# A change to a kernel

A Trainium2 kernel in raw Bass. Each change is traced through the code before it is run; then its result is given, and at the end why.

## The inputs

From the reference program:

~~~python
D_MODEL = 1024
BATCH = 1
SEQ = 128
DEPTH = 1
DEC_BATCH = 1
DEC_SEQ = 128
PAST_LEN = 128
GRID_W = 64
EPS = 1e-6
SSM_WIDTH = D_MODEL // 2
SSM_GROUP = 16
SSM_GROUPS = SSM_WIDTH // SSM_GROUP
SSM_STATE = 64
MLA_HEADS = 8
QK_NOPE = 64
QK_ROPE = 32
V_DIM = 64
Q_RANK = 384
KV_RANK = 256
MLA_WIDTH = MLA_HEADS * V_DIM
MIX_WIDTH = SSM_WIDTH + MLA_WIDTH
IN_WIDTH = SSM_WIDTH + Q_RANK + KV_RANK + QK_ROPE
IN_SPLITS = (SSM_WIDTH, SSM_WIDTH + Q_RANK, SSM_WIDTH + Q_RANK + KV_RANK)
ROPE_BASE = 10000.0
Q_BLOCK = 128
N_KEYS = 128
N_EXPERTS = N_KEYS * N_KEYS
PEER_HEADS = 8
PEER_TOPK = 16
KEY_DIM = 128
TOKEN_BLOCK = 128
kernel_name = "hymba_s5_mla_peer_prefix_dit"
F32 = jnp.float32
~~~

The reference program's inputs, by name, type and shape:

~~~text
x_prompt: float32 [1, 128, 1024]
x_sample: float32 [1, 128, 1024]
c: float32 [1, 1024]
cache_ckv: float32 [1, 1, 128, 256]
cache_krope: float32 [1, 1, 128, 32]
state_ssm: float32 [1, 1, 2, 2, 32, 64]
c_ctx: float32 [1024]
w_mod: float32 [1, 1024, 6144]
b_mod: float32 [1, 6144]
norm1: float32 [1, 1024]
w_in: float32 [1, 1024, 1184]
ssm_lam_re: float32 [1, 2, 32, 64]
ssm_lam_im: float32 [1, 2, 32, 64]
ssm_log_dt: float32 [1, 2, 32]
ssm_b_re: float32 [1, 2, 32, 64, 16]
ssm_b_im: float32 [1, 2, 32, 64, 16]
ssm_c_re: float32 [1, 2, 32, 16, 64]
ssm_c_im: float32 [1, 2, 32, 16, 64]
ssm_d: float32 [1, 512]
w_glu: float32 [1, 512, 512]
q_norm: float32 [1, 384]
w_uq: float32 [1, 384, 768]
kv_norm: float32 [1, 256]
w_uk: float32 [1, 256, 512]
w_uv: float32 [1, 256, 512]
w_out: float32 [1, 1024, 1024]
norm2: float32 [1, 1024]
w_query: float32 [1, 1024, 2048]
sub_keys: float32 [1, 8, 2, 128, 128]
u_table: float32 [1, 16384, 1024]
v_table: float32 [1, 16384, 1024]
final_norm: float32 [1024]
~~~

## The kernel

This version passes the check below. Parts that the changes do not touch are left out, as marked.

~~~python
import math
from contextlib import ExitStack
import numpy as np
import concourse.bass as bass
from concourse import mybir
F32 = mybir.dt.float32
U32 = mybir.dt.uint32
ALU = mybir.AluOpType
ACT = mybir.ActivationFunctionType
AX = mybir.AxisListType
P = 128
G = 2
D = 1024
KD = D // P
EPS = 1e-6
SSM = 512
# ... lines 17 to 19 left out
NC = SSM // P
# ... lines 21 to 25 left out
QKV = QR + ROPE + KVR
# ... lines 27 to 29 left out
PH, TOPK, NKEYS = 8, 16, 128
HI = PH * 2
PICKS = PH * TOPK
BATCH = 4
NB = PICKS // BATCH
NU = G * NB
DEEP = 12
SLOTS = 16
UNITS = 8
# ... lines 39 to 44 left out
LOW = -3.0e38
# ... lines 46 to 50 left out
PAGES += [(f"mod1.{k}", 1 + k % 3) for k in range(1, 8)] + [("glu", 3), ("out0.1", 1)]
PAGES += [("mod2a.0", 15), ("out1.1", 14), ("out0.0", 2), ("mod2a.1", 8), ("out1.0", 13), ("mod2a.2", 9), ("mod2a.3", 15), ("query0.0", 8), ("query0.1", 9)]
PAGES += [(f"mod2b.{i}", (15, 3)[i % 2]) for i in range(4)]
PAGES += [("query1.0", LATE2), ("query1.1", LATE), ("query2.0", 1), ("query2.1", 14), ("query3.0", 8), ("query3.1", 9)]
# ... lines 55 to 66 stand in the diff
        if pick in arriving:
            queue.insert(0, (arriving[pick], None))
        page_, prior = queue.pop(0)
        rows.append(page_)
# ... lines 71 to 73 left out
        if pick - 2 in ADDED:
            queue.append((rows[pick - 2], pick - 2))
        if pick not in ADDED and (page_ != 15 or pick >= 45):
            queue.append((page_, pick))
    return rows, before, uses
ADDED = [2, 5, 9, 13] + list(range(41, 96, 4))
# ... lines 80 to 103 left out
    for name, bank in order:
# ... lines 105 to 110 left out
def layer(nc, x_prompt, x_sample, consts_in, powers_in, w_mod01, w_mod2, b_mod, w_in_u, w_in_qkv, bmat, cmat,
# ... lines 112 to 115 left out
    ROW, ROW_BEFORE, ROW_USE = row_plan()
    with ExitStack() as ctx:
        def sb(name, shape, dt=F32):
            return ctx.enter_context(nc.sbuf_tensor(name, shape, dt))
        def sem(name):
            return ctx.enter_context(nc.semaphore(name))
# ... lines 122 to 128 left out
        mem = sb("mem", [P, MEM])
# ... lines 130 to 134 left out
        hT = sb("hT", [P, KD, G * P])
        mixT = hT
        modrow = sb("modrow", [P, 3, 512])
        brow = sb("brow", [P, 512])
        scol = sb("scol", [P, KD, 32])
        krope = sb("krope", [P, 3, ROPE])
        cqT1 = sb("cqT1", [P, QR])
        ones0 = sb("ones0", [P, 2 * SL])
# ... lines 143 to 149 stand in the diff
            cut[name] = consts[:, at:at + n]
            at += n
        ccol = cut["ccol"].rearrange("p (k g) -> p k g", k=KD)
        lam_sb, dcol, n1col, n2col, qncol, kvcol = (cut[k] for k in ("lam", "dcol", "n1col", "n2col", "qncol", "kvcol"))
# ... lines 154 to 159 left out
        def part(n):
            o[0] += n
            return small[:, o[0] - n:o[0]]
        msx, rstd = part(2), part(2)
        ms_a, rstd_a = part(4), part(4)
        ms_2, rstd_2 = part(2), part(2)
        ms_f, rstd_f = part(2), part(2)
        rad4 = part(DT)
        hlast = part(2 * DT)
        pair_sel = part(4)
        acol, bcol = part(G * KD).rearrange("p (g k) -> p g k", g=G), part(G * KD).rearrange("p (g k) -> p g k", g=G)
        mx, nb, rs, rr = part(8), part(8), part(8), part(8)
        dots, gel, wts = part(SLOTS), part(SLOTS), part(SLOTS)
        krt = part(2 * ROPE).rearrange("p (i a d) -> p i a d", i=2, a=1)
        ssum, rsum = part(2), part(2)
# ... lines 175 to 180 stand in the diff
            o[0] += n
            return mem[:, o[0] - n:o[0]]
        tops = part(64).rearrange("p (i n) -> p i n", i=4)
        topi = part(64).bitcast(U32).rearrange("p (i n) -> p i n", i=4)
        topf = part(64).rearrange("p (i n) -> p i n", i=4)
        best = part(UP).rearrange("p (a n) -> p a n", a=2)
        pos = part(UP).bitcast(U32).rearrange("p (a n) -> p a n", a=2)
# ... lines 188 to 255 left out
        side = modrow[:, 0:3:2, :]
        g2b = late[:, 2048:4096].rearrange("p (g n) -> p g n", g=G)
        fnb, out2 = late[:, 4096:5120], late[:, 5120:6144]
# ... lines 259 to 267 left out
        def row_of(pick):
            return page(ROW[pick])
        filled = [sem(f"bank{b}_filled") for b in range(8)]
        emptied = [sem(f"bank{b}_emptied") for b in range(8)]
        landed = {p: sem(f"page{p}_landed") for p in (0, 1, 2, 3, 4, 5, 6, 7, 8, 9, 13, 14, 15, LATE, LATE2)}
        uq_tail_in = sem("uq_tail_in")
        mod_used = sem("mod_used")
        consts_here, powers_in_, x_in, b_in, c_in, brow_in, late_in = (
            sem(n) for n in ("consts_here", "powers_here", "x_in", "b_in", "c_in", "brow_in", "late_in"))
        kvb_in, keys_in, fn_in, cache_in = (sem(n) for n in ("kvb_in", "keys_in", "fn_in", "cache_in"))
        act_step, dve_step, pool_step, pool_set = sem("act_step"), sem("dve_step"), sem("pool_step"), sem("pool_set")
        silu_ready, dt_ready, lrp_ready, mag_ready, arg_ready, sine_ready, coef_used = (
            sem(n) for n in ("silu_ready", "dt_ready", "lrp_ready", "mag_ready", "arg_ready", "sine_ready", "coef_used"))
        angle_ready, tab_ready, xpow_ready, x0_ready, lag0_ready, ypow_ready = (
            sem(n) for n in ("angle_ready", "tab_ready", "xpow_ready", "x0_ready", "lag0_ready", "ypow_ready"))
        sqx_ready, rstdx_ready, xn_ready = sem("sqx_ready"), sem("rstdx_ready"), sem("xn_ready")
        cols_ready, forward_done, ones_ready, h0_ready = sem("cols_ready"), sem("forward_done"), sem("ones_ready"), sem("h0_ready")
        x0_zeroed = sem("x0_zeroed")
        sqa_ready, rstda_ready, latent_ready, ckv_ready, krope_ready = (
            sem(n) for n in ("sqa_ready", "rstda_ready", "latent_ready", "ckv_ready", "krope_ready"))
        dec_ready, bu_ready, bu_used, prod_ready, v_ready, g_ready, qd_ready, qp_ready, last_ready = (
            sem(n) for n in ("dec_ready", "bu_ready", "bu_used", "prod_ready", "v_ready", "g_ready",
                             "qd_ready", "qp_ready", "last_ready"))
        sum_ready, out_used, cols2_ready, rootd_ready = (sem(n) for n in ("sum_ready", "out_used", "cols2_ready", "rootd_ready"))
        qkv_used, first_ready = sem("qkv_used"), sem("first_ready")
        ut_in, toep_in = ([sem(f"{n}_in{c}") for c in range(NC)] for n in ("ut", "toep"))
        y_ready, ysb_ready, ysh_ready, y_read, yg_ready, ygh_ready, ssm_ready = (
            sem(n) for n in ("y_ready", "ysb_ready", "ysh_ready", "y_read", "yg_ready", "ygh_ready", "ssm_ready"))
        q_ready, k_ready, nb_ready, exp_ready, rr_ready, probs_ready = (
            sem(n) for n in ("q_ready", "k_ready", "nb_ready", "exp_ready", "rr_ready", "probs_ready"))
        g1_ready, sq2_ready, rstd2_ready, h2_ready, g2_ready = (
            sem(n) for n in ("g1_ready", "sq2_ready", "rstd2_ready", "h2_ready", "g2_ready"))
        scores_ready, best_ready, gexp_ready, idx_ready, gates_ready = (
            sem(n) for n in ("scores_ready", "best_ready", "gexp_ready", "idx_ready", "gates_ready"))
        row_landed = {p: sem(f"row{p}_landed") for p in sorted(set(ROW))}
        dots_ready, gel_ready, wts_ready, diag_ready, row_free, row_added = (
# ... lines 304 to 309 stand in the diff
        def wait_filled(eng, name):
            b, n = plan[name]
            eng.wait_ge(filled[b], n)
        def wait_emptied(eng, name):
            b, n = plan[name]
            eng.wait_ge(emptied[b], n)
        def empties(ins, name):
            ins.then_inc(emptied[plan[name][0]], 1)
        def page_at(name):
            return PAGES[ORDER[name]][1]
        def weight(name, cols, k):
            return page(page_at(name))[:, 0:k * cols].rearrange("p (k n) -> p k n", k=k)
# ... lines 322 to 341 left out
        def _(sp):
            def wait_used(name):
                if name in MOD:
                    sp.wait_ge(mod_used, MOD.index(name) + 1)
                else:
                    wait_filled(sp, LAST_USE[name])
            def load(name):
                n, at_ = ORDER[name], page_at(name)
                prior = [p for p, where in PAGES[:n] if where == at_]
                if prior:
                    wait_used(prior[-1])
                src = SRC[name]
                sp.dma_start(page(at_)[:, 0:src.shape[1]], src).then_inc(landed[at_], 16)
            def inputs_to_chunks(c):
                wait_emptied(sp, f"u_{c}")
                for j in range(4):
                    sp.dma_start(ut[:, c, j, :], us[32 * j:32 * j + 32, :, c, :]).then_inc(ut_in[c], 16)
            def kernel_windows(c):
                wait_emptied(sp, "K")
                for j in range(4):
                    rows = kern[32 * j:32 * j + 32, c, :]
                    windows = bass.AP(rows.tensor, rows.offset, [list(rows.ap[0]), [SP_, STEP], [1, STEP * SP_]])
                    sp.dma_start(toep[:, c, j, :], windows).then_inc(toep_in[c], 16)
            sp.dma_start(consts[:, :], consts_in).then_inc(consts_here, 16)
            sp.dma_start(powers.rearrange("p a k -> p (a k)"), powers_in).then_inc(powers_in_, 16)
            sp.dma_start(bm.rearrange("p r a q -> p (r a q)"), bmat).then_inc(b_in, 16)
            for k in range(2):
                load(f"mod0.{k}")
            sp.dma_start(x[:, 0, :], x_prompt).then_inc(x_in, 16)
            sp.dma_start(x[:, 1, :], x_sample).then_inc(x_in, 16)
            for k in range(2, 6):
                load(f"mod0.{k}")
            sp.wait_ge(pool_set, 1)
            sp.dma_start(brow[0:12, :], b_mod).then_inc(brow_in, 16)
            load("mod0.6")
            load("mod0.7")
            sp.dma_start(cm.rearrange("p r a q -> p (r a q)"), cmat).then_inc(c_in, 16)
            load("in_u.0")
            load("in_u.1")
            sp.dma_start(krope[:, 1, :], cache_krope).then_inc(late_in, 16)
            wait_filled(sp, "xT_0_1")
            sp.dma_start(kvb, kv_norm.to_broadcast([P, KVR])).then_inc(kvb_in, 16)
# ... lines 384 to 388 left out
            load("mod1.2")
            sp.wait_ge(coef_used, 1)
            load("uq")
            sp.dma_start(page(0)[:, 1344:1728], w_uq[:, 1920:2304]).then_inc(uq_tail_in, 16)
            load("ukv")
            load("mod1.3")
            for c in range(NC):
# ... lines 396 to 409 stand in the diff
            sp.dma_start(att[1].ckvn[:, 0, :], cache_ckv).then_inc(cache_in, 16)
            load("mod2b.0")
            load("mod2b.1")
            load("query1.0")
            load("mod2b.2")
            sp.wait_ge(sq2_ready, 1)
            load("query1.1")
            load("mod2b.3")
            for n in range(ORDER["query2.0"], len(PAGES)):
# ... lines 419 to 427 stand in the diff
        @block.tensor
        def _(pe):
            def start(name):
                b, n = plan[name]
                if n > 1:
                    pe.wait_ge(emptied[b], n - 1)
                return psum[:, b, :]
            def finish(ins, name):
                ins.then_inc(filled[plan[name][0]], 1)
            def arrived(name):
                at_ = page_at(name)
                pe.wait_ge(landed[at_], 16 * sum(where == at_ for _, where in PAGES[:ORDER[name] + 1]))
# ... lines 440 to 444 left out
            def quad_step(q, k):
                name = f"mq{q}"
                out = start(name) if k == 0 else bank(name)
                arrived(f"mod{q}.{k}")
                w = weight(f"mod{q}.{k}", 512, 4)
                for j in range(4):
                    mm = pe.matmul(out[32 * j:32 * j + 32, :], scol[:, k, :], w[:, j, :], start=k == 0, stop=k == KD - 1,
                                   tile_position=(0, 32 * j))
                if k < KD - 1:
                    mm.then_inc(mod_used, 1)
                else:
                    finish(mm, name)
                    wait_filled(pe, name)
                    pe.sem_inc(mod_used, 1)
                if k == (KD - 3, 0)[q]:
                    bias(q, range(4))
# ... lines 461 to 520 left out
            def kernels():
                pe.wait_ge(x0_ready, 8)
                pe.wait_ge(lag0_ready, 2)
                pe.wait_ge(ypow_ready, 2)
                out = start("K")
                for c in range(NC):
                    for d, at_, lo, hi in ((0, 3, 0, 4), (1, 0, 2, 6)):
                        for r in range(2):
                            for j in range(4):
                                a, o_ = 8 * c + 4 * d + j, 112 * c + SP_ * at_
                                mm = pe.matmul(out[32 * j:32 * j + 32, o_:o_ + SP_ * (hi - lo)], x0[:, a, r, :],
                                               ypow[:, r, a, lo:hi, :].rearrange("p k q -> p (k q)"),
                                               start=c == 0 and d == 0 and r == 0, stop=c == NC - 1 and d == 1 and r == 1,
                                               tile_position=(0, 32 * j), skip_group_check=True)
                finish(mm, "K")
# ... lines 536 to 561 left out
            def y_carried(u, d):
                if d:
                    pe.wait_ge(forward_done, u + 1)
                else:
                    pe.wait_ge(sum_ready, 2 * u + 2)
                out = psum[:, 4 + u % 2, :]
                for j in range(4):
                    a = 4 * d + j
                    for r in range(2):
                        for e in range(2):
                            es, hs = side_of(e), side_of(e ^ d)
                            mm = pe.matmul(out[es, 64 * j:64 * j + 64], ypow[hs, r, 8 * u + a, 1:5, :].rearrange("p k q -> p (k q)"),
                                           chunks(view(u, r)[hs, a, :, 0:CHUNKS], d),
                                           start=False, stop=j == 3 and d == 1 and r == 1, tile_position=(hs.start, es.start))
                mm.then_inc(y_ready if d else forward_done, 1)
# ... lines 577 to 584 left out
            def latents(g, ks):
                if ks[0] == 0:
                    start(f"cq_{g}")
                    start(f"kv_{g}")
                out, out2_ = bank(f"cq_{g}"), bank(f"kv_{g}")
                for k in ks:
                    arrived(f"qkv.{k // 3}")
                    w = page(page_at(f"qkv.{k // 3}"))[:, QKV * (k % 3):QKV * (k % 3) + QKV]
                    mm = pe.matmul(out[:, 0:QR + ROPE], hT[:, k, P * g:P * g + P], w[:, 0:QR + ROPE], start=k == 0, stop=k == KD - 1)
                    if k == KD - 1:
                        finish(mm, f"cq_{g}")
                    mm = pe.matmul(out2_[:, 0:KVR], hT[:, k, P * g:P * g + P], w[:, QR + ROPE:QKV], start=k == 0, stop=k == KD - 1)
                    if k == KD - 1:
                        finish(mm, f"kv_{g}")
                    elif g and k % 3 == 2:
                        mm.then_inc(qkv_used, 1)
            def latents_turned(g):
                pe.wait_ge(latent_ready, g + 1)
                if g:
                    pe.wait_ge(cache_in, 16)
                a = att[g]
                transposes(f"cqT_{g}", [a.cqn[:, P * k:P * k + P] for k in range(3)])
                transposes(f"ckvT_{g}", [a.ckvn[:, b, P * k:P * k + P] for b in range(a.blocks) for k in range(2)])
            def attention_queries(g, q):
                wait_emptied(pe, f"cqT_{g}")
                arrived("uq")
                out = start(f"q_{g}_{q}")
                for k in range(3):
                    if q == 1 and k == 2:
                        pe.wait_ge(uq_tail_in, 16)
                        w = page(0)[:, 1344:1728]
                    else:
                        w = page(page_at("uq"))[:, 384 * (3 * q + k):384 * (3 * q + k) + 384]
                    mm = pe.matmul(out[:, 0:384], att[g].cqT[:, k, :], w, start=k == 0, stop=k == 2)
                finish(mm, f"q_{g}_{q}")
            def attention_keys(g, b, kinds):
                wait_emptied(pe, f"ckvT_{g}")
                arrived("ukv")
                w = weight("ukv", 512, 4)
                for m, kind in enumerate("kv"):
                    if kind in kinds:
                        out = start(f"{kind}{att[g].b0 + b}")
                        for k in range(2):
                            mm = pe.matmul(out, att[g].ckvT[:, b, k, :], w[:, 2 * m + k, :], start=k == 0, stop=k == 1)
                        finish(mm, f"{kind}{att[g].b0 + b}")
# ... lines 630 to 639 left out
            def attention_scores(g, q):
                a = att[g]
                first = a.per * q // 4
                wait_emptied(pe, f"qT_{g}_{first}")
                for b in range(a.blocks):
                    wait_emptied(pe, f"kT_{a.b0 + b}_{first}")
# ... lines 646 to 711 left out
            def queries(g, n, i):
                if i == 0:
                    for q in range(2):
                        wait_emptied(pe, f"h2T_{g}_{q}")
                    start(f"qry_{g}_{n}")
                mm = query_part(f"qry_{g}_{n}", g, n, i)
                if i == 3:
                    finish(mm, f"qry_{g}_{n}")
            def first_queries():
                name = "qry_0_0a"
                out = start(name)
                for q in range(2):
                    wait_emptied(pe, f"h2T_0_{q}")
                    arrived(f"query0.{q}")
                    w = weight(f"query0.{q}", 512, 4)
                    for i in range(2):
                        for k in range(4):
# ... lines 729 to 734 stand in the diff
                finish(query_part("qry_0_0b", 0, 0, 3), "qry_0_0b")
            def score_parts(name, n, parts):
                pe.wait_ge(keys_in, 16)
                out = start(name)
                for i in parts:
                    mm = pe.matmul(out[:, P * i:P * i + P], qryT[:, i, :], keys_sb[:, 4 * n + i, :], start=True, stop=True)
                finish(mm, name)
# ... lines 742 to 746 left out
                score_parts(f"sc_0_0{'ab'[half]}", 0, range(2 * half, 2 * half + 2))
            def accumulate(pick):
                g, first, last = pick // PICKS, pick % PICKS == 0, pick % PICKS == PICKS - 1
                if first:
# ... lines 751 to 760 stand in the diff
                elif g == 0:
                    wait_filled(pe, "acc_0_1")
                    pe.sem_inc(row_free, 1)
            pe.wait_ge(consts_here, 16)
            pe.wait_ge(silu_ready, 1)
            for k in range(6):
                quad_step(0, k)
# ... lines 768 to 779 left out
            input_projection(0)
            input_projection(1)
            input_projection(2)
            s5_in(0)
# ... lines 784 to 827 stand in the diff
            probs_turned(0, 1)
            wait_emptied(pe, "mq1")
            for half in range(2):
                spread_row("g1", 0, half)
# ... lines 832 to 849 left out
            pe.wait_ge(y_read, NC)
# ... lines 851 to 864 left out
            for pick in range(PICKS * G):
# ... lines 866 to 892 left out
                        out_projection(1, 0, range(4, 6))
                elif pick == 41:
                    out_projection(1, 0, range(6, 8), last=True)
# ... lines 896 to 902 stand in the diff
                    scores(0, 2)
                elif pick == 53:
                    normed_turned(1, 1)
                elif pick in (55, 56):
                    turned_back(1, pick - 55)
                elif pick in (57, 58, 59, 60):
                    queries(1, 0, pick - 57)
# ... lines 910 to 934 left out
        def _(act):
            n = [0]
            def step(ins):
                n[0] += 1
                ins.then_inc(act_step, 1)
                act.wait_ge(act_step, n[0])
# ... lines 941 to 948 left out
            def decays(u):
                if u >= 2:
                    act.wait_ge(g_ready, 2 * (u - 1))
                for a in range(8):
                    act.activation(dec[:, u % 2, a, :], ones0[:, :], ACT.Copy, scale=rad4[:, 8 * u + a:8 * u + a + 1]).then_inc(dec_ready, 1)
# ... lines 954 to 971 left out
            def latent_squares(g):
                for i, (name, width) in enumerate(((f"cq_{g}", QR), (f"kv_{g}", KVR))):
                    wait_filled(act, name)
                    act.activation(att[g].cqn[:, 0:width] if i == 0 else att[g].ckvn[:, g, :], bank(name)[:, 0:width], ACT.Square,
                                   accum_out=ms_a[:, 2 * g + i:2 * g + i + 1]).then_inc(sqa_ready, 1)
                act.copy(krope[:, 2 * g, :], bank(f"cq_{g}")[:, QR:QR + ROPE]).then_inc(krope_ready, 1)
            def latents_scaled(g):
# ... lines 979 to 983 left out
                empties(act.activation(a.ckvn[:, g, :], bank(f"kv_{g}")[:, 0:KVR], ACT.Copy,
                                       scale=rstd_a[:, 2 * g + 1:2 * g + 2]), f"kv_{g}")
# ... lines 986 to 1049 left out
            def y_evac(u):
                act.wait_ge(y_ready, u + 1)
# ... lines 1052 to 1056 left out
            def root_spread(g):
                act.wait_ge(rstd2_ready, g + 1)
                act.activation(root_diag[g], ident, ACT.Copy, scale=rstd_2[:, g:g + 1]).then_inc(rootd_ready, 1)
# ... lines 1060 to 1088 left out
            def soft_exp(found, lo, n_):
                act.wait_ge(best_ready, found)
                cut_ = gate[:, lo:lo + n_]
                act.activation(cut_, cut_, ACT.Exp).then_inc(gexp_ready, 1)
            def weigh(pick):
                slot, scalar = pick % DEEP, pick % SLOTS
                cut_ = slice(scalar, scalar + 1)
# ... lines 1096 to 1107 left out
                if pick - SLOTS in ADDED:
                    act.wait_ge(row_added, added_rank(pick - SLOTS))
                act.activation(wts[:, cut_], gel[:, cut_], ACT.Copy, scale=gate[:, pick:pick + 1]).then_inc(wts_ready, 1)
                if pick in ADDED:
                    return
                act.wait_ge(wts_ready, pick + 1)
                if pick >= DEEP and pick - DEEP not in ADDED:
                    act.wait_ge(row_free, summed_rank(pick - DEEP))
                act.activation(diag[:, slot, :], ident, ACT.Copy, scale=wts[:, cut_]).then_inc(diag_ready, 1)
# ... lines 1117 to 1125 left out
            act.activation(cang, cang, ACT.Sin, scale=-TWO_PI, bias=half_pi[:, :]).then_inc(sine_ready, 1)
# ... lines 1127 to 1130 left out
            for g in range(G):
                act.activation(h[:, g, :], x[:, g, :], ACT.Square, accum_out=msx[:, g:g + 1]).then_inc(sqx_ready, 1)
            act.wait_ge(rstdx_ready, 1)
            for g in range(G):
                act.activation(h[:, g, :], x[:, g, :], ACT.Copy, scale=rstd[:, g:g + 1]).then_inc(xn_ready, 1)
# ... lines 1136 to 1144 left out
            for r in range(2):
                act.activation(ypow[:, r, :, 0:6:5, :], cm[:, r, :, :].unsqueeze(2).to_broadcast([P, DT, 2, SP_]), ACT.Copy,
                               scale=1.0 - 2.0 * r).then_inc(lag0_ready, 1)
            act.wait_ge(angle_ready, 1)
            act.activation(tabs[:, 1, :, :], tabs[:, 1, :, :], ACT.Sin, scale=TWO_PI).then_inc(tab_ready, 1)
            input_evac(0)
            act.activation(tabs[:, 0, :, :], tabs[:, 0, :, :], ACT.Sin, scale=-TWO_PI, bias=half_pi[:, :]).then_inc(tab_ready, 1)
# ... lines 1152 to 1198 left out
            act.activation(ygh.rearrange("p g c t -> p c g t"), yT, ACT.Copy, scale=0.5).then_inc(ygh_ready, 1)
# ... lines 1200 to 1222 left out
            for pick in range(PICKS * G):
# ... lines 1224 to 1288 left out
                elif pick == 86:
                    scored(1, 3)
                elif pick in (104, 105, 106, 107):
                    spread_evac("g2", (pick - 104) // 2, pick % 2, g2b[:, (pick - 104) // 2, :], g2_ready)
# ... lines 1293 to 1298 stand in the diff
            def step(ins):
                n[0] += 1
                ins.then_inc(pool_step, 1)
                pool.wait_ge(pool_step, n[0])
# ... lines 1303 to 1313 left out
            def inverse_root(out, src, width, sem_, count, signal):
                pool.wait_ge(sem_, count)
                for lo, hi, w in width:
                    step(pool.tensor_scalar(src[:, lo:hi], src[:, lo:hi], 1.0 / w, EPS, ALU.mult, ALU.add))
                pool.tensor_tensor(out, src, half_neg[:, 0:src.shape[1]], ALU.pow).then_inc(signal, 1)
# ... lines 1319 to 1324 left out
            def s5_turns(u):
# ... lines 1326 to 1328 left out
                for r in range(2):
                    pool.wait_ge(qp_ready, 2 * u + 2)
                    pool.tensor_tensor(view(u, r), view(u, r), view(u, 2 + r), ALU.add).then_inc(sum_ready, 1)
            def s5_last(u):
                pool.wait_ge(sum_ready, 2 * u + 2)
                hl = hlast.rearrange("p (d r c j) -> p d r c j", d=2, r=2, c=NC)
                for r in range(2):
                    pool.tensor_copy(hl[:, :, r, u, :], view(u, r)[:, :, 0, CHUNKS].rearrange("p (d j) -> p d j", d=2)).then_inc(last_ready, 1)
            def available(page_, pick):
                if page_ == SPARE:
                    return
                if page_ == 15:
                    if pick < 45:
                        pool.wait_ge(mod_used, MOD.index("mod2b.2") + 1)
                    else:
                        wait_filled(pool, "at1")
                elif page_ == 3:
                    pool.wait_ge(mod_used, MOD.index("mod2b.3") + 1)
# ... lines 1347 to 1358 left out
            def gather(pick):
                if pick == 0:
                    pool.wait_ge(first_ready, 1)
                elif pick == 1 or pick % BATCH == 0:
                    pool.wait_ge(idx_ready, pick // BATCH + 1)
                if ROW_BEFORE[pick] is None:
                    available(ROW[pick], pick)
                elif ROW_BEFORE[pick] in ADDED:
# ... lines 1367 to 1372 stand in the diff
            for u in range(NC):
                if u + 1 < NC:
                    s5_sums(u + 1)
                if u == 1:
                    inverse_root(rstd_a[:, 0:2], ms_a[:, 0:2], [(0, 1, QR), (1, 2, KVR)], sqa_ready, 2, rstda_ready)
# ... lines 1378 to 1383 left out
            inverse_root(rstd_2[:, 0:1], ms_2[:, 0:1], [(0, 1, D)], sq2_ready, 1, rstd2_ready)
            for pick in range(PICKS * G):
                gather(pick)
                if pick == 4:
                    inverse_root(rstd_a[:, 2:4], ms_a[:, 2:4], [(0, 1, QR), (1, 2, KVR)], sqa_ready, 4, rstda_ready)
                if pick == 53:
# ... lines 1390 to 1396 stand in the diff
            def step(ins):
                n[0] += 1
                ins.then_inc(dve_step, 1)
                dve.wait_ge(dve_step, n[0])
            def tt(out, a, b, op):
                step(dve.tensor_tensor(out, a, b, op))
# ... lines 1403 to 1456 left out
            for r, op in ((0, ALU.subtract), (1, ALU.add)):
                tt(xrow[:, r], by_row(bm, r), steps_back(cre), ALU.mult)
                tt(sparer, by_row(bm, 1 - r), steps_back(cim), ALU.mult)
                ins = dve.tensor_tensor(xrow[:, r], xrow[:, r], sparer, op)
# ... lines 1461 to 1505 left out
            def s5_scans(u):
                dve.wait_ge(dec_ready, 8 * (u + 1))
                dve.wait_ge(h0_ready, 2 * u + 2)
                for r in range(2):
                    dve.wait_ge(v_ready, 2 * u + r + 1)
                    dve.tensor_tensor_scan(work[u][:, 2 * r + 1, :], dec[:, u % 2, :, :].rearrange("p a n -> p (a n)"),
                                           work[u][:, 2 * r, :], 0.0, ALU.mult, ALU.add).then_inc(g_ready, 1)
            def s5_turns(u):
                dve.wait_ge(g_ready, 2 * u + 2)
                dve.tensor_tensor(view(u, 0), view(u, 1), table(u, 0, 0, SL), ALU.mult).then_inc(qd_ready, 1)
                for g in range(G):
                    ins = dve.scalar_tensor_tensor(view(u, 2)[:, :, g, :], view(u, 3)[:, :, g, :], -1.0, tabs[:, 1, 8 * u:8 * u + 8, :],
                                                   ALU.mult, ALU.mult)
                ins.then_inc(qd_ready, 1)
            def skip(c):
                dve.wait_ge(ysh_ready, c + 1)
                for g in range(G):
                    ins = dve.scalar_tensor_tensor(yT[:, c, g, :].rearrange("p (n s) -> p n s", s=STEP),
# ... lines 1524 to 1527 left out
            def gated(g):
                dve.wait_ge(ygh_ready, 1)
                wait_emptied(dve, f"glu{g}")
                dve.scalar_tensor_tensor(ygh[:, 1, :, :] if g else mixT[:, 0:4, 0:P], th, 1.0, ygh[:, g, :, :],
                                         ALU.add, ALU.mult).then_inc(ssm_ready, 1)
# ... lines 1533 to 1546 left out
            def residual(g, half):
                name, cut_ = f"mix_{g}_{half}", slice(512 * half, 512 * half + 512)
# ... lines 1549 to 1574 left out
            def square_sum(g):
                dve.tensor_tensor_reduce(out=tmpB[g], in0=x[:, g, :], in1=x[:, g, :], scale=1.0, scalar=0.0,
                                         op0=ALU.mult, op1=ALU.add, accum_out=ms_2[:, g:g + 1]).then_inc(sq2_ready, 1)
# ... lines 1578 to 1598 left out
            def tables_second(heads):
# ... lines 1600 to 1603 left out
                pair = tops[:, tables].rearrange("p (a r) n -> p a r n", r=2)
# ... lines 1605 to 1611 left out
            def pairs_second(u, heads):
                lo, hi = heads
                top8([cand2[:, a, :] for a in range(hi - lo)], cand2, best[:, lo:hi], pos[:, lo:hi], 8)
                ins = dve.tensor_tensor(gates(u)[:, lo:hi], best[:, lo:hi], best[:, lo:hi, 0:1].to_broadcast([P, hi - lo, TOPK]),
# ... lines 1616 to 1629 left out
            def top8(rows, spare, out_v, out_i, first_):
                for r, row in enumerate(rows):
                    last = dve.max(out_v[:, r, first_:first_ + 8], row)
                step(last)
                for r, row in enumerate(rows):
                    last = dve.max_index(out_i[:, r, first_:first_ + 8], out_v[:, r, first_:first_ + 8], row)
                    if first_ == 0:
                        last = dve.match_replace(spare[:, r, :], out_v[:, r, 0:8], row, LOW)
# ... lines 1638 to 1640 left out
            def number(u, heads=(0, 2), ranks=(0, TOPK)):
# ... lines 1642 to 1657 left out
                step(dve.scalar_tensor_tensor(ids, numbers[:, lo:hi, 0, 0:m], float(NKEYS), numbers[:, lo:hi, 1, 0:m], ALU.mult, ALU.add))
                dve.sem_inc(idx_ready, (hi - lo) * m // BATCH)
            def normalise(u, part_, heads=(0, 2)):
                lo, hi = heads
                g_, n_ = gates(u)[:, lo:hi], hi - lo
                dve.wait_ge(gexp_ready, part_ + 1)
                step(dve.tensor_reduce(ssum[:, 0:n_], g_, AX.X, ALU.add))
# ... lines 1665 to 1675 stand in the diff
            def add_row(pick):
                rank = added_rank(pick)
                dve.wait_ge(wts_ready, pick + 1)
                row = row_of(pick)[:, D:2 * D].rearrange("p (a n) -> p a n", a=2)
                weight_ = wts[:, pick % SLOTS:pick % SLOTS + 1]
                if rank == 1:
                    ins = dve.tensor_scalar(side, row, weight_, None, ALU.mult)
                else:
# ... lines 1684 to 1711 stand in the diff
            s5_products(1)
            s5_scans(0)
            s5_turns(0)
            dve.scalar_tensor_tensor(yb_, yb_, -1.0, spare, ALU.mult, ALU.subtract).then_inc(ypow_ready, 1)
# ... lines 1716 to 1740 left out
            dve.scalar_tensor_tensor(first_idx, topi[:, 0, 0:1], float(NKEYS), topi[:, 1, 0:1], ALU.mult, ALU.add).then_inc(first_ready, 1)
# ... lines 1742 to 1747 left out
            for pick in range(PICKS * G):
# ... lines 1749 to 1768 left out
                    probs_scaled(1)
                elif pick == 44:
                    residual(1, 0)
                elif pick == 46:
# ... lines 1773 to 1781 stand in the diff
                    at_, left = divmod(pick - first_, every)
                    if left == 0 and 0 <= at_ < 10:
# ... lines 1784 to 1791 stand in the diff
    row = (np.arange(tokens) // grid).astype(np.float32)[:, None] * inv
    col = (np.arange(tokens) % grid).astype(np.float32)[:, None] * inv
    ang = np.concatenate([row, row, col, col], axis=-1)
    sign = np.where((np.arange(ROPE) // (ROPE // 4)) % 2 == 0, -1.0, 1.0)
    return np.stack([np.cos(ang), np.sin(ang) * sign], axis=1).astype(np.float32)
# ... lines 1797 to 1817 left out
    return np.eye(P, dtype=np.float32).reshape(P, 2, STEP, SP_).transpose(0, 2, 1, 3).reshape(P, P)
def modulation_steps(w):
    w = np.asarray(w).reshape(KD, P, 12, 512)
    first = w[:, :, 0:8].reshape(KD, P, 2, 2048).transpose(2, 0, 1, 3)
    last = w[:, :, 8:12].reshape(4, 2, P, 2, 2, 512).transpose(3, 0, 2, 1, 4, 5).reshape(2, 4, P, 2048)
# ... lines 1823 to 1827 left out
def kernel(**inputs):
# ... lines 1829 to 1845 left out
    arrays = {
# ... lines 1847 to 1850 left out
        "w_in_qkv": by_partition(np.concatenate([w_in[:, SSM:SSM + QR], w_in[:, SSM + QR + KVR:], w_in[:, SSM + QR:SSM + QR + KVR]],
                                                axis=1), QKV)[0],
# ... lines 1853 to 1872 left out
~~~

## The check

Each version is built for the chip and then run in the instruction-level simulator with its race detector on. The run must end, and the outputs must be finite and agree with the reference within bounds. A version can fail by a data race, a semaphore race, a deadlock, NaN or inf, wrong values, a read of memory that it has not written, or a refusal by the build. The simulator fills memory that was never written with NaN and refuses most reads of bytes that still belong to an earlier tile. The race detector takes semaphore waits and drains, with what follows from them, as order. Queue order serves between TensorE's matmuls and transposes, except in the row-tile case below; on another engine it does not order a compute instruction's write after an earlier compute instruction's read, whatever the distance. It also counts as data races, when nothing orders them, two engines on one PSUM bank and 32-partition quadrant, reads included; two matmuls from different row tiles of one tiling mode into one bank and quadrant; and two Pool instructions in which different Q7 cores both read or both write the same 16 partitions, the cores being counted from each operand's start partition. A wait on an engine's compute instruction covers its earlier compute instructions. Most reads of SBUF or PSUM bytes last written under another tensor's name are refused, padding included.

## Change 1, to the kernel above

~~~diff
--- before.py
+++ after.py
@@ -55,12 +55,13 @@
 ORDER = {name: n for n, (name, _) in enumerate(PAGES)}
 SCORED = [0, 0, 1, 2, 4, 5, 3, 6, 7]
 BY_TANH = [28, 29, 30, 31]
+LAST = PICKS * G - 1
 CUBE, ROOT = 0.044715, math.sqrt(2.0 / math.pi)
 FIRST_SEARCH = [15, 16, 17, 18, 20, 21, 22, 24, 25, 27]
 SEARCH = {2: (54, 1), 3: (77, 2)} | {u: (32 * u - 30, 2) for u in range(4, 8)}
 def row_plan():
     free = [SPARE, 15, 3, 4, 5, 2, 13]
-    arriving = {11: 0, 45: 15, 54: 6, 55: 7, 86: 1, 87: 14, 92: 8}
+    arriving = {11: 0, 45: 15, 54: 6, 55: 7, 89: 1, 90: 14, 97: 8}
     rows, before, uses, queue = [], [], [], [(p, None) for p in free]
     count = {}
     for pick in range(PICKS * G):
@@ -143,7 +144,7 @@
         half_neg = sb("half_neg", [P, 4])
         half_pi = sb("half_pi", [P, 1])
         consts = sb("consts", [P, sum(n for _, n in CONSTS)])
-        small = sb("small", [P, 819])
+        small = sb("small", [P, 821])
         psum = ctx.enter_context(nc.psum_tensor("psum", [P, 8, 512], F32))
         cut, at = {}, 0
         for name, n in CONSTS:
@@ -175,6 +176,7 @@
         idx = part(PICKS * G).bitcast(U32)
         gate = part(PICKS * G)
         first_idx = part(1).bitcast(U32)
+        last_idx = part(2).bitcast(U32)
         inner, half_dot = part(1), part(1)
         o = [12 * PAGE + DEEP * P]
         def part(n):
@@ -304,6 +306,9 @@
             sem(n) for n in ("dots_ready", "gel_ready", "wts_ready", "diag_ready", "row_free", "row_added"))
         sqf_ready, rstdf_ready, y_out_ready, stored = sem("sqf_ready"), sem("rstdf_ready"), sem("y_out_ready"), sem("stored")
         ckv_stored, ssm_stored = sem("ckv_stored"), sem("ssm_stored")
+        low_summed, low_squared, low_normed, low_out = sem("low_summed"), sem("low_squared"), sem("low_normed"), sem("low_out")
+        last_u_landed, last_idx_ready = sem("last_u_landed"), sem("last_idx_ready")
+        ms_low = msx[:, 0:1]
         block = ctx.enter_context(nc.Block())
         def bank(name):
             return psum[:, plan[name][0], :]
@@ -396,14 +401,15 @@
                 kernel_windows(c)
                 load(f"mod1.{4 + c}")
             load("glu")
-            load("out0.1")
+            sp.wait_ge(y_ready, 2)
+            load("out1.1")
             sp.wait_ge(last_ready, 2 * NC)
             load("mod2a.0")
-            sp.wait_ge(y_ready, 2)
-            load("out1.1")
+            load("out0.1")
+            sp.wait_ge(y_ready, NC)
+            load("mod2a.1")
             load("out0.0")
-            sp.wait_ge(y_ready, NC)
-            for n in range(ORDER["mod2a.1"], ORDER["mod2b.0"]):
+            for n in range(ORDER["mod2a.1"] + 1, ORDER["mod2b.0"]):
                 load(PAGES[n][0])
             sp.dma_start(page(10), keys).then_inc(keys_in, 16)
             wait_filled(sp, "at0")
@@ -419,9 +425,11 @@
                 load(PAGES[n][0])
             sp.wait_ge(best_ready, 8)
             sp.dma_start(fnb, final_norm.to_broadcast([P, D])).then_inc(fn_in, 16)
-            for g, y in enumerate((y_prompt, y_sample)):
-                sp.wait_ge(y_out_ready, g + 1)
-                sp.dma_start(y, h[:, g, :]).then_inc(stored, 16)
+            sp.wait_ge(y_out_ready, 1)
+            sp.dma_start(y_prompt, h[:, 0, :]).then_inc(stored, 16)
+            sp.wait_ge(low_out, 1)
+            sp.wait_ge(y_out_ready, 2)
+            sp.dma_start(y_sample, h[:, 1, :]).then_inc(stored, 16)
             sp.wait_ge(stored, 2 * 16)
             sp.wait_ge(ckv_stored, 2 * 16)
             sp.wait_ge(ssm_stored, 16)
@@ -729,6 +737,16 @@
                             mm = pe.matmul(out[:, P * i:P * i + P], w[:, k, P * i:P * i + P], hT[:, 4 * q + k, 0:P],
                                            start=q == 0 and i == 0 and k == 0, stop=q == 1 and i == 1 and k == 3)
                 finish(mm, name)
+            def third_queries(q, pair):
+                out = bank("qry_0_2") if q or pair else start("qry_0_2")
+                arrived(f"query2.{q}")
+                w = weight(f"query2.{q}", 512, 4)
+                for i in (2 * pair, 2 * pair + 1):
+                    for k in range(4):
+                        mm = pe.matmul(out[:, P * i:P * i + P], w[:, k, P * i:P * i + P], hT[:, 4 * q + k, 0:P],
+                                       start=q == 0 and i == 0 and k == 0, stop=q == 1 and i == 3 and k == 3)
+                if q and pair:
+                    finish(mm, "qry_0_2")
             def second_queries():
                 start("qry_0_0b")
                 query_part("qry_0_0b", 0, 0, 2)
@@ -751,10 +769,13 @@
                     for half in range(2):
                         start(f"acc_{g}_{half}")
                 pe.wait_ge(diag_ready, summed_rank(pick))
-                for half in range(2):
+                if pick == LAST:
+                    pe.wait_ge(row_landed[ROW[pick]], 16 * ROW_USE[pick])
+                for half in range(1 if pick == LAST else 0, 2):
+                    ends = pick == LAST - 1 if g == 1 and half == 0 else last
                     mm = pe.matmul(bank(f"acc_{g}_{half}"), diag[:, pick % DEEP, :],
-                                   row_of(pick)[:, D + 512 * half:D + 512 * half + 512], start=first, stop=last)
-                    if last:
+                                   row_of(pick)[:, D + 512 * half:D + 512 * half + 512], start=first, stop=ends)
+                    if ends:
                         finish(mm, f"acc_{g}_{half}")
                 if not last:
                     mm.then_inc(row_free, 1)
@@ -784,44 +805,46 @@
             input_projection(3)
             s5_in(1)
             input_weights(2)
+            latents(0, (0, 1))
             input_weights(3)
-            latents(0, (0, 1))
+            latents(0, (2,))
             s5_in(2)
-            latents(0, (2, 3, 4, 5, 6, 7))
+            latents(0, (3, 4, 5))
             quad_step(1, 0)
+            kernels()
+            latents(0, (6, 7))
             s5_in(3)
-            kernels()
             quad_step(1, 1)
             quad_step(1, 2)
-            latents_turned(0)
             y_local(0)
             y_carried(0, 0)
-            attention_queries(0, 0)
+            quad_step(1, 3)
             y_carried(0, 1)
             y_local(1)
+            latents_turned(0)
+            quad_step(1, 4)
+            attention_queries(0, 0)
             y_carried(1, 0)
-            quad_step(1, 3)
-            y_carried(1, 1)
             pe.wait_ge(bu_used, NC)
             attention_queries(0, 1)
+            y_carried(1, 1)
+            quad_step(1, 5)
+            attention_keys(0, 0, "kv")
             y_spread(0)
             y_spread(1)
-            attention_keys(0, 0, "kv")
-            quad_step(1, 4)
             queries_turned(0)
             keys_turned(0, 0)
             y_local(2)
             y_carried(2, 0)
-            quad_step(1, 5)
+            quad_step(1, 6)
             y_carried(2, 1)
             attention_scores(0, 0)
             attention_scores(0, 1)
             y_local(3)
             y_carried(3, 0)
-            quad_step(1, 6)
+            quad_step(1, 7)
             y_carried(3, 1)
             y_spread(2)
-            quad_step(1, 7)
             y_spread(3)
             pair_step("a", 0)
             probs_turned(0, 0)
@@ -896,7 +919,7 @@
                 elif pick in (42, 43):
                     out_projection(1, 1, range(2 * pick - 80, 2 * pick - 78), last=pick == 43)
                 elif pick in (47, 48, 49, 50):
-                    queries(0, 2, pick - 47)
+                    third_queries((pick - 47) // 2, (pick - 47) % 2)
                 elif pick == 51:
                     normed_turned(1, 0)
                 elif pick == 52:
@@ -1293,6 +1316,11 @@
                 for u, (first_, every) in SEARCH.items():
                     if pick == first_ + 9 * every:
                         soft_exp(2 * u + 2, UP * u, UP)
+            act.wait_ge(low_summed, 1)
+            act.activation(h[:, 1, 0:512], x[:, 1, 0:512], ACT.Square, accum_out=ms_low).then_inc(low_squared, 1)
+            act.wait_ge(low_normed, 1)
+            act.wait_ge(rstdf_ready, 2)
+            act.activation(h[:, 1, 0:512], out2[:, 0:512], ACT.Copy, scale=rstd_f[:, 1:2]).then_inc(low_out, 1)
         @block.gpsimd
         def _(pool):
             n = [0]
@@ -1367,6 +1395,14 @@
                     pool.wait_ge(row_added, added_rank(ROW_BEFORE[pick]))
                 else:
                     pool.wait_ge(row_free, summed_rank(ROW_BEFORE[pick]))
+                if pick == LAST:
+                    halves_of_rows = uv_table.rearrange("n (s d) -> (n s) d", s=2)
+                    pool.wait_ge(last_idx_ready, 2)
+                    pool.indirect_dma_start(row_of(pick)[:, 0:D], None, halves_of_rows,
+                                            bass.IndirectOffsetOnAxis(ap=last_idx[:, 0:1], axis=0)).then_inc(last_u_landed, 16)
+                    pool.indirect_dma_start(row_of(pick)[:, D:2 * D], None, halves_of_rows,
+                                            bass.IndirectOffsetOnAxis(ap=last_idx[:, 1:2], axis=0)).then_inc(row_landed[ROW[pick]], 16)
+                    return
                 pool.indirect_dma_start(row_of(pick), None, uv_table,
                                         bass.IndirectOffsetOnAxis(ap=idx[:, pick:pick + 1] if pick else first_idx, axis=0)).then_inc(row_landed[ROW[pick]], 16)
             s5_sums(0)
@@ -1390,7 +1426,11 @@
                     inverse_root(rstd_2[:, 1:2], ms_2[:, 1:2], [(0, 1, D)], sq2_ready, 2, rstd2_ready)
                 if pick == 4 * (NB + 8):
                     inverse_root(rstd_f[:, 0:1], ms_f[:, 0:1], [(0, 1, D)], sqf_ready, 1, rstdf_ready)
-            inverse_root(rstd_f[:, 1:2], ms_f[:, 1:2], [(0, 1, D)], sqf_ready, 2, rstdf_ready)
+            pool.wait_ge(low_squared, 1)
+            step(pool.tensor_scalar(ms_low, ms_low, 1.0 / D, EPS, ALU.mult, ALU.add))
+            pool.wait_ge(sqf_ready, 2)
+            step(pool.tensor_scalar(ms_f[:, 1:2], ms_f[:, 1:2], 1.0 / D, ms_low, ALU.mult, ALU.add))
+            pool.tensor_tensor(rstd_f[:, 1:2], ms_f[:, 1:2], half_neg[:, 0:1], ALU.pow).then_inc(rstdf_ready, 1)
         @block.vector
         def _(dve):
             n = [0]
@@ -1665,11 +1705,18 @@
                 step(dve.reciprocal(rsum[:, 0:n_], ssum[:, 0:n_]))
                 step(dve.tensor_tensor(g_, g_, rsum[:, 0:n_].unsqueeze(2).to_broadcast([P, n_, TOPK]), ALU.mult))
                 dve.sem_inc(gates_ready, n_ * BATCH)
+            def last_row_halves():
+                dve.wait_ge(idx_ready, NU)
+                for i in range(2):
+                    dve.tensor_scalar(last_idx[:, i:i + 1], idx[:, LAST:LAST + 1], 2.0, float(i), ALU.mult, ALU.add).then_inc(last_idx_ready, 1)
             def product(pick):
                 slot, row = pick % SLOTS, row_of(pick)
                 if pick % PICKS == 0:
                     dve.wait_ge(h2_ready, pick // PICKS + 1)
-                dve.wait_ge(row_landed[ROW[pick]], 16 * ROW_USE[pick])
+                if pick == LAST:
+                    dve.wait_ge(last_u_landed, 16)
+                else:
+                    dve.wait_ge(row_landed[ROW[pick]], 16 * ROW_USE[pick])
                 dve.tensor_tensor_reduce(out=row[:, 0:D], in0=row[:, 0:D], in1=h[:, pick // PICKS, :],
                                          scale=1.0, scalar=0.0, op0=ALU.mult, op1=ALU.add,
                                          accum_out=dots[:, slot:slot + 1]).then_inc(dots_ready, 1)
@@ -1684,28 +1731,48 @@
                     dve.wait_ge(row_added, rank - 1)
                     ins = dve.scalar_tensor_tensor(side, row, weight_, side, ALU.mult, ALU.add)
                 ins.then_inc(row_added, 1)
-            def add_experts(g):
-                dve.wait_ge(g2_ready, 2 * g + 2)
+            def prompt_experts():
+                dve.wait_ge(g2_ready, 2)
                 for half in range(2):
-                    name, cut_ = f"acc_{g}_{half}", slice(512 * half, 512 * half + 512)
+                    name, cut_ = f"acc_0_{half}", slice(512 * half, 512 * half + 512)
                     wait_filled(dve, name)
-                    if g == 0:
-                        dve.wait_ge(row_added, len(ADDED))
-                        empties(dve.tensor_tensor(out2[:, cut_], bank(name), side[:, half, :], ALU.add), name)
-                        wait_emptied(dve, name)
-                        tt(out2[:, cut_], out2[:, cut_], g2b[:, g, cut_], ALU.mult)
-                    else:
-                        empties(dve.tensor_tensor(out2[:, cut_], bank(name), g2b[:, g, cut_], ALU.mult), name)
-                        wait_emptied(dve, name)
-                    tt(x[:, g, cut_], x[:, g, cut_], out2[:, cut_], ALU.add)
-                dve.tensor_tensor_reduce(out=out2, in0=x[:, g, :], in1=x[:, g, :], scale=1.0, scalar=0.0,
-                                         op0=ALU.mult, op1=ALU.add, accum_out=ms_f[:, g:g + 1]).then_inc(sqf_ready, 1)
-                dve.wait_ge(sqf_ready, g + 1)
-            def finish_group(g):
-                dve.wait_ge(rstdf_ready, g + 1)
+                    dve.wait_ge(row_added, len(ADDED))
+                    empties(dve.tensor_tensor(out2[:, cut_], bank(name), side[:, half, :], ALU.add), name)
+                    wait_emptied(dve, name)
+                    tt(out2[:, cut_], out2[:, cut_], g2b[:, 0, cut_], ALU.mult)
+                    tt(x[:, 0, cut_], x[:, 0, cut_], out2[:, cut_], ALU.add)
+                dve.tensor_tensor_reduce(out=out2, in0=x[:, 0, :], in1=x[:, 0, :], scale=1.0, scalar=0.0,
+                                         op0=ALU.mult, op1=ALU.add, accum_out=ms_f[:, 0:1]).then_inc(sqf_ready, 1)
+                dve.wait_ge(sqf_ready, 1)
+            def finish_prompt():
+                dve.wait_ge(rstdf_ready, 1)
                 dve.wait_ge(fn_in, 16)
-                dve.scalar_tensor_tensor(h[:, g, :], x[:, g, :], rstd_f[:, g:g + 1], fnb,
-                                         ALU.mult, ALU.mult).then_inc(y_out_ready, 1)
+                dve.scalar_tensor_tensor(h[:, 0, :], x[:, 0, :], rstd_f[:, 0:1], fnb, ALU.mult, ALU.mult).then_inc(y_out_ready, 1)
+            def sample_half(half):
+                name, cut_ = f"acc_1_{half}", slice(512 * half, 512 * half + 512)
+                dve.wait_ge(g2_ready, 4)
+                wait_filled(dve, name)
+                empties(dve.tensor_tensor(out2[:, cut_], bank(name), g2b[:, 1, cut_], ALU.mult), name)
+                wait_emptied(dve, name)
+                tt(x[:, 1, cut_], x[:, 1, cut_], out2[:, cut_], ALU.add)
+            def finish_sample():
+                low = row_of(LAST)[:, D:D + 512]
+                dve.wait_ge(g2_ready, 4)
+                dve.wait_ge(row_landed[ROW[LAST]], 16 * ROW_USE[LAST])
+                tt(low, low, g2b[:, 1, 0:512], ALU.mult)
+                sample_half(0)
+                dve.wait_ge(wts_ready, LAST + 1)
+                dve.scalar_tensor_tensor(x[:, 1, 0:512], low, wts[:, LAST % SLOTS:LAST % SLOTS + 1], x[:, 1, 0:512],
+                                         ALU.mult, ALU.add).then_inc(low_summed, 1)
+                sample_half(1)
+                high = x[:, 1, 512:D]
+                dve.tensor_tensor_reduce(out=out2[:, 512:D], in0=high, in1=high, scale=1.0, scalar=0.0,
+                                         op0=ALU.mult, op1=ALU.add, accum_out=ms_f[:, 1:2]).then_inc(sqf_ready, 1)
+                dve.wait_ge(low_summed, 1)
+                dve.wait_ge(fn_in, 16)
+                dve.tensor_tensor(out2[:, 0:512], x[:, 1, 0:512], fnb[:, 0:512], ALU.mult).then_inc(low_normed, 1)
+                dve.wait_ge(rstdf_ready, 2)
+                dve.scalar_tensor_tensor(h[:, 1, 512:D], high, rstd_f[:, 1:2], fnb[:, 512:D], ALU.mult, ALU.mult).then_inc(y_out_ready, 1)
             s5_products(0)
             tt(spare, mat(cm, 0), lag_im, ALU.mult)
             dve.sem_inc(coef_used, 1)
@@ -1773,9 +1840,9 @@
                     residual(1, 1)
                     square_sum(1)
                 elif pick == PICKS + 23:
-                    add_experts(0)
+                    prompt_experts()
                 elif pick == PICKS + 51:
-                    finish_group(0)
+                    finish_prompt()
                 if pick in (26, 27, 28, 29):
                     softmax_max(1, pick - 26)
                 for u, (first_, every) in SEARCH.items():
@@ -1784,8 +1851,9 @@
                         search(u, at_)
                     elif pick == first_ + 9 * every + 2:
                         normalise(u, u + 1)
-            add_experts(1)
-            finish_group(1)
+                        if u == UNITS - 1:
+                            last_row_halves()
+            finish_sample()
 def rope_tables(tokens=P, grid=64, base=10000.0):
     half = ROPE // 2
     inv = (1.0 / (np.float32(base) ** (np.arange(0, half, 2, dtype=np.float32) / np.float32(half)))).astype(np.float32)
~~~

### Trace

1. The diff, in order.
 - `LAST` = 255; `arriving` moves page 1 from 86 to 89, 14 from 87 to 90, 8 from 92 to 97.
 - `small` 819 to 821; `last_idx = part(2)`; six semaphores; `ms_low = msx[:, 0:1]`.
 - SP: `out1.1` goes ahead of the `last_ready` wait, `out0.1` after `mod2a.0`, `mod2a.1` before `out0.0`; the final stores are split.
 - PE: `third_queries`; `accumulate` at 254 and 255; the mixer phase is reordered.
 - ACT: square and scaled copy of the low half of the sample.
 - Pool: gather 255 in two DMAs; a new last root.
 - DVE: `last_row_halves`, `product`, `prompt_experts`, `finish_sample`.

2. Space and names. `last_idx` needs 2 columns and `small` grows by exactly 2. `msx[:, 0:1]` was written by ACT and used by the root before `rstdx_ready`, on which ACT then waited. Reuse stays under the name `small`, and ACT writes it again before Pool reads. The printed semaphores come to about 150 plus 6, below the 256 on the core, of which some are reserved.

3. Row plan. Is the queue ever empty? It starts with 7 pages, loses page 15 once and gains 0, 15, 6 and 7, so about 10 pages circulate at pick 88. Later arrival only delays a page's first row use. `ROW`, `ROW_BEFORE` and `ROW_USE` are recomputed together, so the counts follow. No starvation.

4. Index for the last row. `dve.wait_ge(idx_ready, NU)` needs 64. Each unit gives 2*16/4 = 8, and 8 units give 64. Unit 7 starts at 194, with step 9 at 212 and `normalise` at 214, where `last_row_halves` runs; `number(7)` is expected earlier. Values are 2e and 2e+1, at most 32767, exact in the Vector engine's fp32. Two increments meet `last_idx_ready` 2. The table rearranged to (2N, D) puts u at 2e and v at 2e+1, matching the two destinations.

5. Gather 255. Both DMAs follow the `row_free` wait on the previous row in that page. They use different semaphores, each with one increment of 16, so neither fills the other's count. The DMA page's warning about two DMAs sharing a semaphore does not apply. `product(255)` waits `last_u_landed` 16 and touches only `row[:, 0:D]`. The v half is read by PE and DVE after `row_landed`, at 16*ROW_USE. Closed.

6. Accumulation. At 254, half 0 has `ends` true and is finished; half 1's `mm` carries `row_free`. At 255 only half 1 runs, with stop true, and finishes `acc_1_1`. For g = 0, `ends` equals `last`. Picks 254 and 255 are outside `ADDED`. Does DVE's in-place `tt(low, low, ...)` hit PE's read? DVE uses D to D+511, PE D+512 onward: disjoint. DVE reads the bank of `acc_1_0` while PE writes another bank.

7. Arithmetic of the low half. x + acc*g2 + (v*g2)*w equals the old sum. `low` is stepped, `wts_ready` 256 is awaited, and x is stepped by `sample_half(0)`. The square sums are ms_f/D + (ms_low/D + EPS), which equals the old mean plus EPS. The Pool `tensor_scalar` takes one immediate and one [P,1] fp32 operand in SBUF. `half_neg[:, 0:1]` matches the [P,1] shape.

8. Hazards in the tail. ACT writes `h[:, 1, 0:512]`, which `product(255)` read; `low_summed` is a later DVE instruction and covers it. ACT's second write waits `rstdf_ready` 2, which follows `low_squared` through Pool, so write after write is ordered. `out2` low was last read by a stepped add, and ACT reads it after `low_normed`. DVE's write to the high half of h follows `rstdf_ready` 2, which depends on its own `sqf_ready` 2. SP waits both `low_out` and `y_out_ready` 2. Is there a cycle? Pool needs `low_squared` and `sqf_ready`, and neither needs Pool's last root. Closed.

9. `third_queries`. Calls 47 to 50 give (q, pair) = (0,0), (0,1), (1,0), (1,1). Only the first matmul has start, which clears the bank's bits over all four quadrants; i = 1, 2, 3 find them clear and overwrite; q = 1 adds. This is the one-start idiom that the Trainium skill's PSUM page allows for disjoint columns. h2T of the prompt was awaited by `first_queries`. Finish comes at (1,1), before `scores(0, 2)`.

10. SP against PE. mod1.4 (page 2) needs mod1.1 used, mod1.5 needs mod1.2, mod1.6 needs mod1.3, mod1.7 needs mod1.4. PE runs `quad_step(1, 3)` before `y_local(1)`, `y_local(3)` after `quad_step(1, 5)`, and `quad_step(1, 7)` last. `kernel_windows(3)` waits for mod1.6's load, which needs step 3 only. `mod_used` stays in the order 0 to 7. The SP loop still loads every page once, and pages 1, 2, 8, 14 and 15 keep their per-page order, so `arrived` counts hold. No cycle in the printed lines.

11. `kernels()` now precedes `latents(0, (6, 7))` and `s5_in(3)`. It needs `ypow_ready` 2, which on DVE follows `s5_products(1)`, `s5_scans(0)` and `s5_turns(0)`. These need projections 0 and 1, issued earlier. The bank plan and parts of the ACT order are left out, so whether K's bank follows one of the moved names cannot be settled.

12. `out1.1` on page 14 used to wait `last_ready` 8 and `y_ready` 2, and now waits only the latter. Could `s5_last(1)` on Pool still be reading `view(1, r)` there? `y_carried(1, 0)` waits `sum_ready` 4, which does not cover a later Pool read. This is a fault only if that column lies in page 14; the placement of `work` is left out. `mod2a.0`, on page 15, and `mod2a.1` keep `last_ready`, and `mod2a.1` also keeps `y_ready` NC.

13. Weighing. The tail, the split gather and the query regrouping close on printed lines. Two places rest on omitted layout: bank order under the new PE sequence (a deadlock if wrong) and page 14 against `s5_last(1)` (a data race if wrong). Neither is shown to fail. The riskiest new access is ACT's write of `h[:, 1, 0:512]`, closed by `act.wait_ge(low_summed, 1)`. The forecast is a pass, with a data race as the main alternative.

Verdict before the run: it passes the check (chance of passing: 66 in 100).

### Result

The version failed with a data race.

~~~text
RaceCondition: Single-core race (core 0)
WRITE(mem) without proper synchronization with prior op READ(mem) which is Pool instruction #35, but this WRITE is only synchronized with Pool instructions through #34. The current op is SDMA packets on HWDGE queue of SP (qSPDynamicHW) engines 0,1,2,3,4,5,6,7,8,9,10,11,12,13,14,15 (#66 on engine 0).
Prior Instruction I-5309 :  PL TensorCopy wait:S[sum_ready]>=4 out=[dt.float32@small_set+56:[[821, 128], [32, 2], [1, 4]]] in=[dt.float32@mem_set+28896:[[34112, 128], [66, 8]]]  update:S[last_ready]++1
Current Instruction I-146 :  SP DMACopy wait:S[y_ready]>=2 out=[dt.float32@mem_set+28672:[[34112, 128], [1, 2048]]] in=[dt.float32@w_out_set+526336:[[4096, 128], [1, 2048]]] queue=qSPDynamicHW mode=Copy oob_is_err=True cce_op=AluOpType.bypass single_packet=False ant_dge_precooked=True  update:S[page14_landed]+=16
~~~

## Trying a fix

Step 12 found this fault: SP's `out1.1` DMA (I-146) waits `y_ready` 2 and writes `mem` from 28672, page 14, while Pool #35 of `s5_last(1)` reads from 28896; sync reaches #34. `last_ready` 4 covers both copies without restoring the later wait for 8.

~~~diff
--- before.py
+++ after.py
@@ -403,4 +403,5 @@
             load("glu")
             sp.wait_ge(y_ready, 2)
+            sp.wait_ge(last_ready, 4)
             load("out1.1")
             sp.wait_ge(last_ready, 2 * NC)
~~~

Each `s5_last` gives two increments, so 4 completes units 0 and 1; later Pool increments follow their own waits on `sum_ready`. The copies need only `sum_ready` 4, which `y_ready` 2 already needs, so a cycle is unlikely. `out0.1`, `mod2a.0` and `mod2a.1` remain behind `last_ready` 8. A second race in the reordered mixer or the tail, hidden until now, is the main risk. Chance of passing: 80 in 100.

The patched version passed the check.

The run confirms that the wait for `last_ready` 4 closes the race and that no deadlock or further fault shows in the simulator; the patched version was not run on a chip. The patch cures the fault. The lines that call `s5_last` are left out, so the try's sentence that the copies need only `sum_ready` 4 was not settled by printed code: Pool runs its queue in order, and a copy also waits for what stands before it. The completed run, not the printed code, shows that no cycle arises. The patch gives up only the overlap of the `out1.1` load with those Pool copies, and keeps the load ahead of the wait for 8. No other printed place needs the same mending.

## Why change 1 failed

The deciding rule, that a write must be ordered after another engine's earlier read by a semaphore wait or a drain, or by what follows from one, comes from the check. Before the change, `sp.wait_ge(last_ready, 2 * NC)` ahead of the load supplied that order. A chip is exposed too: the Trainium skill's overview says engines run in parallel and synchronize only through semaphores. A late copy would put output weights into `hlast`; how often is not known (not run).

The trace in hindsight. Step 12 asked the right question, then stopped because "the placement of `work` is left out". Step 13 counted it as not shown to fail.

The printed order hinted at the placement. Before the change, `sp.wait_ge(y_ready, 2)` stood directly before `load("out1.1")`. `y_ready` 2 marks the end of PE's reads of `view(1, r)`, so the natural reason for that wait is that page 14 holds part of `work[1]`. Step 13 also misplaced the risk: it called ACT's write of `h[:, 1, 0:512]` the riskiest new access, while the unordered one was the write to page 14.

Step 13 also named a deadlock from bank order under the new PE sequence. The patched version keeps that sequence and ran through, so it does not have that fault in the simulator.

To carry over. When a load moves ahead of a semaphore wait, list every engine's last read and last write of the bytes it overwrites, and use the waits that remain beside the load as evidence of what the page holds. A wait that covers the matmul readers does not cover a Pool copy issued after the sums they waited for.
